# A change to a kernel

A Trainium2 kernel in Tile for eight cores. Each change is traced through the code before it is run; then its result is given, and at the end why.

## The inputs

From the reference program:

~~~python
D_MODEL = 1024
BATCH = 1
SEQ = 1024
DEPTH = 1
CHUNK = 64
A_HEADS = 8
A_KV_HEADS = 2
A_HEAD_DIM = 64
A_GROUP = A_HEADS // A_KV_HEADS
A_WINDOW = 128
A_WIN_CHUNKS = A_WINDOW // CHUNK
A_KEYS = A_WIN_CHUNKS * CHUNK
B_HEADS = 4
B_HEAD_DIM = 128
CONV_WIDTH = 4
PEER_HEADS = 8
N_KEYS = 128
N_EXPERTS = N_KEYS * N_KEYS
PEER_QUERY_DIM = 256
PEER_TOPK = 16
PEER_TOKEN_BLOCK = 128
LN_EPS = 1e-5
NORM_EPS = 1e-6
DN_ALPHA = (2 * DEPTH) ** 0.25
DN_BETA = (8 * DEPTH) ** -0.25
A_Q_W = A_HEADS * A_HEAD_DIM
A_KV_W = A_KV_HEADS * A_HEAD_DIM
B_W = B_HEADS * B_HEAD_DIM
MIX_WIDTH = A_Q_W + B_W
IN_WIDTHS = (A_Q_W, A_KV_W, A_KV_W, 3 * B_W, B_W, B_HEADS, B_HEADS)
IN_PROJ_W = sum(IN_WIDTHS)
IN_SPLITS = tuple(int(s) for s in np.cumsum(IN_WIDTHS)[:-1])
kernel_name = 'hybrid_swa_gdn_peer_deepnorm'
~~~

The reference program's inputs, by name, type and shape, before any split over the cores:

~~~text
x: bfloat16 [1, 1024, 1024]
ln_in_g: bfloat16 [1024]
ln_in_b: bfloat16 [1024]
w_in: bfloat16 [1, 1024, 2824]
conv_w: bfloat16 [1, 4, 1536]
a_sinks: bfloat16 [1, 8]
b_a_log: bfloat16 [1, 4]
b_dt_bias: bfloat16 [1, 4]
b_norm_w: bfloat16 [1, 128]
w_out: bfloat16 [1, 1024, 1024]
ln1_g: bfloat16 [1, 1024]
ln1_b: bfloat16 [1, 1024]
w_query: bfloat16 [1, 1024, 2048]
sub_keys: bfloat16 [1, 8, 2, 128, 128]
expert_u: bfloat16 [1, 16384, 1024]
expert_v: bfloat16 [1, 16384, 1024]
ln2_g: bfloat16 [1, 1024]
ln2_b: bfloat16 [1, 1024]
~~~

## The kernel

This version passes the check below. Parts that the changes do not touch are left out, as marked.

~~~python
import numpy as np
import ml_dtypes
import concourse.bass as bass
import concourse.tile as tile
from concourse import mybir
BF = mybir.dt.bfloat16
F16 = mybir.dt.float16
F32 = mybir.dt.float32
I32 = mybir.dt.int32
ACT = mybir.ActivationFunctionType
OP = mybir.AluOpType
AX = mybir.AxisListType
GROUPS = [list(range(8))]
ALPHA = 2.0 ** 0.25
LN_EPS = 1e-5
NORM_EPS = 1e-6
PAIRS = [(a, 16 // (a + 1)) for a in range(8)]
NCAND = sum(n for _, n in PAIRS) + 8
LEVELS = 6
def input_shard_spec():
    eight = ("core_a", "core_b", "hbm")
    return {"expert_u": (None, eight, None), "expert_v": (None, eight, None)}
# ... lines 23 to 65 left out
    idt = np.eye(128).astype(np.float16)
    idb = np.concatenate([np.eye(128), np.broadcast_to(np.repeat(np.arange(128), 2)[None, :], (128, 256))], axis=1).astype(ml_dtypes.bfloat16)
    return idt, idb, cb, off, cf, foff, ci, flag, mrow
def kernel(tc, ins, outs):
    nc = tc.nc
    V, S, G, T, D = nc.vector, nc.scalar, nc.gpsimd, nc.tensor, nc.sync
# ... lines 72 to 89 left out
    keep = tc.alloc_tile_pool(name="keep", bufs=1)
    ps = tc.alloc_tile_pool(name="ps", bufs=6, space=bass.MemoryType.PSUM)
    def pst(name, dt=F32, tag="p", n=512):
        return ps.tile([128, n if dt == F32 else 2 * n], dt, name=name, tag=tag, bufs={"p": 5, "q": 2, "w": 1}[tag])
    def fl(ap):
        return ap.rearrange("p a b -> p (a b)")
    uT = keep.tile([128, 16, 8, 128], BF, name="uT")
    hAll = keep.tile([128, 8, 8, 128], F16, name="hAll")
    wb = keep.tile([128, 8, 2056], BF, name="wb", tag="b1")
    wat = keep.tile([128, 8, 768], BF, name="wat", tag="b2")
    hT1 = keep.tile([128, 8, 128], F16, name="hT1")
    sel4 = keep.tile([128, 896], F16, name="sel4")
    idt = sel4[:, 384:512]
    idb = keep.tile([128, 384], BF, name="idb")
    identb = idb[:, 0:128]
    iota2 = idb[:, 128:384]
    mhalf = keep.tile([128, 16], F32, name="mhalf")
    one1 = keep.tile([128, 1], F32, name="one1")
    g2b = keep.tile([128, 2, 256], BF, name="g2b")
    epsl = keep.tile([128, 1], F32, name="epsl")
    G.memset(epsl[:], LN_EPS / ALPHA ** 2)
    skT = keep.tile([128, 16, 128], BF, name="skT")
    cf = keep.tile([128, cf_np.shape[1]], F32, name="cf")
    ci = keep.tile([128, 128], I32, name="ci")
    colv = keep.tile([128, 80], F32, name="colv")
    wt0 = keep.tile([128, 512], F16, name="wt0")
# ... lines 116 to 119 left out
    eps6 = keep.tile([128, 1], F32, name="eps6")
    G.memset(eps6[:], NORM_EPS)
    w1 = tc.alloc_tile_pool(name="w1", bufs=1)
    wa = tc.alloc_tile_pool(name="wa", bufs=1)
    xo = wa.tile([128, 1024], BF, name="xo")
    xh = wa.tile([64, 1024], BF, name="xh")
    vecs = wa.tile([128, 128], BF, name="vecs")
# ... lines 127 to 136 left out
    flag = w1.tile([128, 1], F32, name="flag")
    mrow = w1.tile([128, 1], F32, name="mrow")
    msk = w1.tile([128, 8], F32, name="msk")
    D.dma_start(out=flag[:], in_=flag_d[bass.ds(pid, 1), :, :].rearrange("o p f -> (o p) f"))
    def wload(t, c0, c1, base):
        D.dma_start(out=t[:, :, c0 - base:c1 - base], in_=w_in[:, c0:c1].rearrange("(k p) c -> p k c", p=128))
    wload(wb, 1280, 1792, 768)
    wload(wb, 2816, 2824, 768)
    small = w1.tile([128, 16], BF, name="small")
# ... lines 146 to 148 left out
    cb = w1.tile([128, cb_np.shape[1]], F16, name="cb")
# ... lines 150 to 158 left out
    nw = w1.tile([128, 128], BF, name="nw")
    D.dma_start(out=nw[:], in_=ins["b_norm_w"][0:1, :].to_broadcast([128, 128]))
    wo = w1.tile([128, 8, 1024], BF, name="wo")
    skn = w1.tile([128, 16, 128], BF, name="skn")
    D.dma_start(out=ci[:], in_=ci_d[:, :])
    D.dma_start(out=skn[:], in_=sk[:, :, :, :].rearrange("h p n c -> n (h p) c"))
    def uload(a, b):
        D.dma_start(out=uT[:, a:b, :, :].rearrange("p e k c -> p e (k c)"), in_=eu[128 * a:128 * b, :].rearrange("(e p) d -> p e d", p=128))
# ... lines 167 to 169 left out
    def C(k, a=0, n=128):
        return cb[:, off[k] + a:off[k] + a + n]
    def CF(k, a=0, n=128):
        return cf[:, foff[k] + a:foff[k] + a + n]
    def b4(ap, n=4):
        return ap.unsqueeze(1).to_broadcast([128, n, 128])
    def rsq(out, in_, eps, scale=1.0):
        n, m = out.shape[0], out.shape[1]
        V.tensor_scalar(out, in_, scale, eps, OP.mult, OP.add)
        V.reciprocal(out, out)
        S.activation(out, out, ACT.Sqrt)
    def stats(srcs, n, nm, pool, eps):
        st = pool.tile([n, len(srcs), 6], F32, name="st" + nm)
        mv = pool.tile([n, 2], F32, name="mv" + nm)
        rs = pool.tile([n, 1], F32, name="rs" + nm)
        nb = pool.tile([n, 1], F32, name="nb" + nm)
        for i in range(len(srcs)):
            V.bn_stats(st[:, i, :], srcs[i])
        V.bn_aggr(mv[:], fl(st[:]))
        rsq(rs[:], mv[:, 1:2], eps)
        V.scalar_tensor_tensor(nb[:], mv[:, 0:1], -1.0, rs[:], OP.mult, OP.mult)
        return mv, rs, nb
    ET = mybir.EngineType
    order = tc.manual_schedule(engines={ET.PE, ET.Activation, ET.DVE})
    order.__enter__()
    cp = (V.tensor_copy, S.copy)
    pwarm = pst("pwarm", tag="w")
    def warm(n):
        for _ in range(n):
            T.matmul(pwarm[:], wt0[:, 0:128], wt0[:], start=True, stop=True)
    def warms(n):
        for _ in range(n):
            T.matmul(pwarm[:, 0:128], wt0[:, 0:128], wt0[:, 0:128], start=True, stop=True)
    S.preload_act_table_set("sqrt_and_others")
    warm(8)
    xno = wa.tile([128, 1024], F16, name="xno")
    xnh = wa.tile([64, 1024], F16, name="xnh")
# ... lines 207 to 209 left out
    jk = wa.tile([64, 1024], BF, name="jk")
    sto = w1.tile([128, 2, 6], F32, name="sto")
    mvo = w1.tile([128, 2], F32, name="mvo")
    rso = w1.tile([128, 1], F32, name="rso")
    mvh = w1.tile([64, 4], F32, name="mvh")
# ... lines 215 to 223 left out
    dg = wa.tile([128, 12, 4, 128], BF, name="dg")
    BLK = [4, 5, 6, 7, 8, 9, 10, 11, 0, 1, 2, 3]
    def mkdg(b, eng):
        sc = colv[:, 32 + b:80:12].unsqueeze(2).to_broadcast([128, 4, 128])
        eng.tensor_tensor(dg[:, b, :, :], b4(identb), sc, OP.mult)
# ... lines 229 to 231 left out
    hT = w1.tile([128, 8, 192], F16, name="hT")
# ... lines 233 to 250 left out
    xc = wa.tile([128, 12, 131], F16, name="xc")
    pcs = {}
    def chan(n, eng=None):
        if n % 2 == 0:
            pcs[n // 2] = pst("pc")
        pc = pcs[n // 2]
        b = n % 2
        c0 = 128 * BLK[n]
        for k in range(8):
            T.matmul(pc[:, 131 * b:131 * (b + 1)], wb[:, k, c0:c0 + 128], hT[:, k, 61:192], start=k == 0, stop=k == 7)
        if eng:
            eng(fl(xc[:, n - 1:n + 1, :]), pc[:, 0:262])
    qkv = w1.tile([128, 12, 128], F16, name="qkv")
    zs = w1.tile([128, 512], F16, name="zs")
    def conv(g, half=None):
        if half != 1:
            pcs["cv"] = pst("pcv")
        pcv = pcs["cv"]
        for b in range(4):
            if half is not None and b // 2 != half:
                continue
            s = 4 * g + b
            for tp in range(4):
                T.matmul(pcv[:, 128 * b:128 * (b + 1)], xc[:, s, tp:tp + 128], dg[:, BLK[s], tp, :], start=tp == 0, stop=tp == 3)
        if half != 0:
            S.activation(fl(qkv[:, BLK[4 * g]:BLK[4 * g] + 4, :]), pcv[:], ACT.Silu)
    eg = w1.tile([128, 16], F32, name="eg")
    decT = w1.tile([128, 4, 128], F16, name="decT")
    ab = w1.tile([128, 8], F32, name="ab")
    gt = w1.tile([128, 8, 4], F32, name="gt")
    eal = w1.tile([128, 4], F32, name="eal")
    beta = w1.tile([128, 4], F32, name="beta")
    nbeta = w1.tile([128, 4], F32, name="nbeta")
    gu = wa.tile([128, 4, 128], F32, name="gu")
    gg = gt[:, 4, :]
    sq = wa.tile([128, 8, 128], F16, name="sq")
    ssq = w1.tile([128, 8], F32, name="ssq")
    rq = w1.tile([128, 8], F32, name="rq")
    fac = w1.tile([128, 24], F32, name="fac")
    qk = w1.tile([128, 4, 4, 128], F16, name="qk", tag="t4")
    wk = w1.tile([128, 4, 2, 128], F16, name="wk")
    kd = w1.tile([128, 4, 128], F16, name="kd")
    qkT = w1.tile([128, 4, 4, 128], F16, name="qkT")
    dgl = w1.tile([128, 2, 4, 128], F16, name="dgl")
    qa = w1.tile([128, 8, 128], F16, name="qa")
    G.memset(qa[:], 0.0)
    mT = w1.tile([128, 4, 128], F16, name="mT")
    inT = w1.tile([128, 4, 128], F16, name="inT")
    cnT = w1.tile([128, LEVELS, 4, 128], F16, name="cnT", tag="t8")
    dT = w1.tile([128, 4, 128], F16, name="dTl")
    dn = w1.tile([128, 4, 128], F16, name="dnl")
    ka = w1.tile([128, 192], F16, name="ka")
    va0 = w1.tile([128, 128], F16, name="va0")
    kk = w1.tile([128, 2, 192], F16, name="kk")
    va1 = w1.tile([64, 128], F16, name="va1")
    def l2s(o):
        V.tensor_tensor(sq[:, o:o + 4, :], qkv[:, o:o + 4, :], qkv[:, o:o + 4, :], OP.mult)
    def l2(o):
        V.tensor_reduce(ssq[:, o:o + 4], sq[:, o:o + 4, :], AX.X, OP.add)
        if o:
            S.activation(rq[:, o:o + 4], ssq[:, o:o + 4], ACT.Ln, bias=eps6[:])
            S.activation(rq[:, o:o + 4], rq[:, o:o + 4], ACT.Exp, scale=-0.5)
        else:
            V.tensor_scalar(rq[:, o:o + 4], ssq[:, o:o + 4], NORM_EPS, None, OP.add)
            G.tensor_tensor(rq[:, o:o + 4], rq[:, o:o + 4], mhalf[:, 0:4], OP.pow)
    def scl(dst, o, f):
        V.tensor_tensor(dst, qkv[:, o:o + 4, :], f.unsqueeze(2).to_broadcast([128, 4, 128]), OP.mult)
    def tr4(n, eng):
        pt = pst("pt", F16)
        for h in range(4):
            T.transpose(pt[:, 128 * h:128 * (h + 1)], qk[:, n, h, :], idt)
        eng(fl(qkT[:, n, :, :]), pt[:, 0:512])
# ... lines 323 to 331 left out
    S.activation(gt[:, 5, :], ab[:, 4:8], ACT.Exp, scale=-1.0)
    S.activation(gt[:, 2, :], gt[:, 1, :], ACT.Exp, scale=-1.0)
    S.activation(gt[:, 2, :], gt[:, 2, :], ACT.Ln, bias=one1[:])
    S.preload_act_table_set("silu_and_others")
    chan(1, V.tensor_copy)
    chan(2)
    chan(3, V.tensor_copy)
    V.scalar_tensor_tensor(gt[:, 3, :], gt[:, 0, :], 0.0, gt[:, 2, :], OP.max, OP.add)
    V.scalar_tensor_tensor(gt[:, 4, :], gt[:, 3, :], -1.0, eal[:], OP.mult, OP.mult)
    for h in range(4):
# ... lines 342 to 349 left out
    for h in range(4):
        T.matmul(pd[:, 128 * h:128 * (h + 1)], gu[:, h, :], CF("tri"), start=True, stop=True)
    S.preload_act_table_set("natural_log_exp_and_others")
    l2s(4)
    l2(4)
    V.tensor_scalar(gt[:, 5, :], gt[:, 5, :], 1.0, None, OP.add)
    V.reciprocal(beta[:], gt[:, 5, :])
    V.tensor_scalar(nbeta[:], beta[:], -1.0, None, OP.mult)
    V.tensor_scalar(gt[:, 6, :], beta[:], 2.0, None, OP.mult)
    V.tensor_tensor(mT[:], b4(idt), gt[:, 6, :].unsqueeze(2).to_broadcast([128, 4, 128]), OP.mult)
    S.activation(eg[:], pg[:, 0:16], ACT.Exp)
    S.activation(fl(decT[:]), pd[:], ACT.Exp)
    chan(4)
    pbb = pst("pbb")
    T.matmul(pbb[:], wt0[:, 0:128], fl(mT[:]), start=True, stop=True)
    chan(5, S.copy)
    scl(qk[:, 2, :, :], 4, rq[:, 4:8])
    V.tensor_tensor(qk[:, 3, :, :], pbb[:].rearrange("p (a b) -> p a b", a=4), decT[:], OP.mult)
    V.tensor_tensor(cnT[:, 0, :, :], qk[:, 3, :, :], b4(C("lv", 0)), OP.mult)
    tr4(2, S.copy)
    chan(6)
    pkk = pst("pkk")
    for h in range(4):
        T.matmul(pkk[:, 128 * h:128 * (h + 1)], qkT[:, 2, h, :], qkT[:, 2, h, :], start=True, stop=True)
    pk4 = pkk[:].rearrange("p (a b) -> p a b", a=4)
    V.tensor_tensor(dT[:], pk4, cnT[:, 0, :, :], OP.mult)
    V.tensor_tensor(dT[:], dT[:], b4(idt), OP.add)
    V.tensor_tensor(mT[:], pk4, qk[:, 3, :, :], OP.mult)
    V.tensor_tensor(cnT[:, 1, :, :], mT[:], b4(C("lv", 128)), OP.mult)
    V.tensor_tensor(fac[:, 12:16], rq[:, 4:8], beta[:], OP.mult)
    V.tensor_tensor(fac[:, 16:20], fac[:, 12:16], eg[:, 0:4], OP.mult)
    V.scalar_tensor_tensor(fac[:, 20:24], rq[:, 4:8], -1.0, eg[:, 4:8], OP.mult, OP.mult)
    chan(7, S.copy)
    S.preload_act_table_set("silu_and_others")
    chan(8)
    conv(1, 0)
    pt = pst("ptd", F16)
    for h in range(4):
        T.transpose(pt[:, 128 * h:128 * (h + 1)], dT[:, h, :], idt)
    S.copy(fl(dn[:]), pt[:, 0:512])
    conv(1, 1)
    G.tensor_tensor(kd[:], qkv[:, 4:8, :], fac[:, 20:24].unsqueeze(2).to_broadcast([128, 4, 128]), OP.mult)
    for c in range(2):
        G.tensor_tensor(dgl[:, c, :, :], b4(idt), eg[:, 8 + 4 * c:12 + 4 * c].unsqueeze(2).to_broadcast([128, 4, 128]), OP.mult)
    bia = C("bias", 0, 1536).rearrange("p (h e) -> p h e", h=8)
    G.tensor_scalar(bia[:, :, 0:64], bia[:, :, 0:64], mrow[:], None, OP.add)
    def f_qa(js):
        def f():
            if js[0] == 0:
                pcs["qa"] = pst("pq", tag="q")
            pq = pcs["qa"]
            for j in js:
                for k in range(8):
                    T.matmul(pq[:, 128 * j:128 * (j + 1)], wat[:, k, 128 * j:128 * (j + 1)], hT[:, k, 64:192], start=k == 0, stop=k == 7)
            if js[-1] == 3:
                S.activation(qa[0:64, 0:8:2, :], pq[0:64, :].rearrange("p (a b) -> p a b", a=4), ACT.Copy, scale=0.125)
                S.activation(qa[64:128, 1:8:2, :], pq[64:128, :].rearrange("p (a b) -> p a b", a=4), ACT.Copy, scale=0.125)
        return f
    def f_ka():
        pk = pst("pk", tag="q")
        for k in range(8):
            T.matmul(pk[:, 0:192], wat[:, k, 512:640], hT[:, k, :], start=k == 0, stop=k == 7)
        V.tensor_copy(ka[:], pk[:, 0:192])
    def f_va():
        pcs["va"] = pst("pva", tag="q")
        for k in range(8):
            T.matmul(pcs["va"][:, 0:128], hT[:, k, 0:128], wat[:, k, 640:768], start=k == 0, stop=k == 7)
        V.tensor_copy(va0[:], pcs["va"][:, 0:128])
    def f_vb():
        pvb = pst("pvb", tag="q")
        for k in range(8):
            T.matmul(pvb[0:64, 0:128], hT[:, k, 128:192], wat[:, k, 640:768], start=k == 0, stop=k == 7)
        V.tensor_copy(va1[:], pvb[0:64, 0:128])
    def f_z(n):
        if n == 0:
            pcs["z"] = pst("pz", tag="q")
        for k in range(4 * n, 4 * n + 4):
            T.matmul(pcs["z"][:], hT[:, k, 64:192], wb[:, k, 1536:2048], start=k == 0, stop=k == 7)
        if n:
            pass
    def f_wv(h0):
        for h in (h0, h0 + 1):
            S.activation(wk[:, h, 0, :], qkv[:, 8 + h, :], ACT.Copy, scale=nbeta[:, h:h + 1])
    def f_kbe():
        scl(wk[:, :, 1, :], 4, fac[:, 16:20])
    def f_q0():
        G.tensor_scalar(fac[:, 0:4], rq[:, 0:4], 128.0 ** -0.5, None, OP.mult)
        G.tensor_tensor(fac[:, 4:8], fac[:, 0:4], eg[:, 0:4], OP.mult)
        for n in range(2):
            G.tensor_tensor(qk[:, n, :, :], qkv[:, 0:4, :], fac[:, 4 * n:4 * n + 4].unsqueeze(2).to_broadcast([128, 4, 128]), OP.mult)
        G.tensor_tensor(inT[:], decT[:], b4(C("triT")), OP.mult)
    def f_cn(l):
        return lambda: V.tensor_tensor(cnT[:, l, :, :], mT[:], b4(C("lv", 128 * l)), OP.mult)
    fills = [[f_cn(2), lambda: chan(9, V.tensor_copy)], [f_cn(3), lambda: chan(10), lambda: chan(11, S.copy)],
             [lambda: conv(2, 0), f_cn(4)], [lambda: conv(2, 1), f_kbe],
             [f_qa((0,)), lambda: l2s(0), lambda: f_wv(0)], [f_qa((1,)), lambda: l2(0), lambda: f_wv(2)],
             [f_qa((2,)), f_cn(5), f_q0], [f_qa((3,))],
             [f_ka], [f_va]]
    cur = [(dT[:, 2 * g:2 * g + 2, :], dn[:, 2 * g:2 * g + 2, :]) for g in range(2)]
    for l in range(1, LEVELS):
        ys = []
        for g in range(2):
            py = pst("py")
            for h in range(2):
                T.matmul(py[:, 128 * h:128 * (h + 1)], cnT[:, l, 2 * g + h, :], cur[g][1][:, h, :], start=True, stop=False)
                T.matmul(py[:, 128 * h:128 * (h + 1)], idt, idt, start=False, stop=True)
            y = w1.tile([128, 2, 128], F16, name="y%d%d" % (g, l % 2))
            cp[g](fl(y[:]), py[:, 0:256])
            ys.append(y)
        for f in fills[2 * l - 2]:
            f()
        new = []
        for g in range(2):
            last = l == LEVELS - 1
            pn = pst("pn")
            for h in range(2):
                T.matmul(pn[:, 128 * h:128 * (h + 1)], ys[g][:, h, :], cur[g][0][:, h, :], start=True, stop=True)
                if not last:
                    T.matmul(pn[:, 256 + 128 * h:256 + 128 * (h + 1)], cur[g][0][:, h, :], ys[g][:, h, :], start=True, stop=True)
            nx = w1.tile([128, 2, 2, 128], F16, name="nx%d%d" % (g, l % 2))
            w = 256 if last else 512
            cp[g](nx[:].rearrange("p a b c -> p (a b c)")[:, 0:w], pn[:, 0:w])
            new.append((nx[:, 0, :, :], nx[:, 1, :, :]))
        cur = new
        for f in fills[2 * l - 1]:
            f()
    def f_kk():
        pk2 = pst("pk2", tag="q")
        for n in range(2):
            T.matmul(pk2[:, 192 * n:192 * (n + 1)], C("dup", 128 * n), ka[:], start=True, stop=True)
        S.copy(fl(kk[:]), pk2[:, 0:384])
    def DT(h):
        return cur[h // 2][0][:, h % 2, :]
    wa.release()
    wm = tc.alloc_tile_pool(name="wm", bufs=1, reuse_waits="tile")
    wkc = wm.tile([128, 4, 2, 128], F16, name="wkc")
    for hh in range(2):
        pw = pst("pw")
        for h in range(2):
            T.matmul(pw[:, 256 * h:256 * (h + 1)], DT(2 * hh + h), fl(wk[:, 2 * hh + h, :, :]), start=True, stop=True)
        cp[hh](wkc[:, 2 * hh:2 * hh + 2, :, :].rearrange("p a b c -> p (a b c)"), pw[:])
    S.preload_act_table_set("exp_and_others")
    aT = wm.tile([128, 2, 4, 128], F16, name="aT")
    a0 = wm.tile([128, 4, 128], F16, name="a0")
    b0 = wm.tile([128, 4, 128], F16, name="b0")
    def op_d(c):
        pa = pst("pa")
        T.matmul(pa[:], idt, fl(dgl[:, c, :, :]), start=True, stop=False, skip_group_check=True)
        return pa
    def op_a(c, l_, r_, dst, eng, pa=None):
        pa = pa or op_d(c)
        for h in range(4):
            T.matmul(pa[:, 128 * h:128 * (h + 1)], l_(h), r_(h), start=False, stop=True, skip_group_check=True)
        eng(dst, pa[:])
    r0, r1 = slice(0, 64), slice(64, 128)
    pa1 = op_d(1)
    f_vb()
    op_a(1, lambda h: wkc[r1, h, 1, :], lambda h: kd[r1, h, :], fl(aT[:, 1, :, :]), V.tensor_copy, pa1)
    pb = pst("pb")
    for h in range(4):
        T.matmul(pb[:, 128 * h:128 * (h + 1)], kd[r0, h, :], wkc[r0, h, 0, :], start=True, stop=True)
    S.copy(fl(b0[:]), pb[:])
    op_a(0, lambda h: kd[r0, h, :], lambda h: wkc[r0, h, 1, :], fl(a0[:]), V.tensor_copy)
    pbt = pst("pbt", tag="q")
    for h in range(4):
        T.matmul(pbt[:, 128 * h:128 * (h + 1)], kd[r1, h, :], wkc[r1, h, 0, :], start=h == 0, stop=False, skip_group_check=True)
    f_kk()
    atb = wm.tile([128, 1024], F16, name="atb", tag="ab2")
    for h in range(4):
        T.matmul(pbt[:, 128 * h:128 * (h + 1)], aT[:, 1, h, :], b0[:, h, :], start=False, stop=True, skip_group_check=True)
    S.copy(atb[:, 512:1024], pbt[:])
    for g in range(2):
        pat = pst("pat")
        for h in (2 * g, 2 * g + 1):
            T.matmul(pat[:, 128 * (h % 2):128 * (h % 2) + 128], a0[:, h, :], aT[:, 1, h, :], start=True, stop=True)
        cp[g](atb[:, 256 * g:256 * (g + 1)], pat[:, 0:256])
    sAll = hAll[:].rearrange("p r k t -> p r (k t)")
    with tc.collective(replica_groups=GROUPS, shared_outs=[sAll], sems=1) as cc:
        inc = cc.remote_dma_broadcast_einops(sAll, atb[:], remote_sem=cc.sems[0], repeat="R p f -> S p R f")
        cc.wait_inc(cc.sems[0], inc, acquire=[sAll])
    wqs = keep.tile([128, 8, 2048], BF, name="wqs", tag="b1")
    G.tensor_copy(wqs[:, :, 0:1], sAll[:, :, 0:1])
    for k in range(8):
        D.dma_start(out=wqs[:, k, :], in_=wq[128 * k:128 * (k + 1), :])
    nws = wm.tile([128, 128], F16, name="nws")
    zw = wm.tile([128, 4, 128], F16, name="zw")
    mx = wm.tile([128, 8], F32, name="mx")
    nmx = wm.tile([128, 8], F32, name="nmx")
    esk = wm.tile([128, 8], F32, name="esk")
    den = wm.tile([128, 8], F32, name="den")
    prT = wm.tile([128, 8, 128], F16, name="prT", tag="a2")
    prT2 = wm.tile([64, 8, 128], F16, name="prT2")
    yt = wm.tile([128, 1024], F16, name="yt")
    yT = wm.tile([128, 8, 128], F16, name="yT")
    mid = wm.tile([128, 8, 128], F16, name="mid")
    G.tensor_tensor(mid[:, 4:8, :], b4(idt), msk[:, 4:8].unsqueeze(2).to_broadcast([128, 4, 128]), OP.mult)
    G.tensor_tensor(mid[:, 1:4, :], b4(idt, 3), msk[:, 1:4].unsqueeze(2).to_broadcast([128, 3, 128]), OP.mult)
    b5m = wm.tile([128, 512], F16, name="b5m")
    G.tensor_scalar(b5m[:], sAll[:, 5, 512:1024], msk[:, 7:8], None, OP.mult)
    def f_u(e, eng=None):
        for m in range(2):
            pt = pst("pu", BF)
            for k in range(4):
                T.transpose(pt[:, 128 * k:128 * (k + 1)], uT[:, e, 4 * m + k, :], identb)
            (eng or cp[m])(fl(uT[:, e, 4 * m:4 * m + 4, :]), pt[:, 0:512])
    def f_ue(e, m, eng):
        pt = pst("pu", BF)
        for k in range(4):
            T.transpose(pt[:, 128 * k:128 * (k + 1)], uT[:, e, 4 * m + k, :], identb)
        return lambda: eng(fl(uT[:, e, 4 * m:4 * m + 4, :]), pt[:, 0:512])
    def f_uh(e, m, eng):
        f_ue(e, m, eng)()
    for g2 in range(4):
        p_ = pst("psc")
        h0 = 4 * (g2 // 2) + g2 % 2
        T.matmul(p_[:, 0:384], idt, bia[:, h0:h0 + 3:2, :], start=True, stop=False, skip_group_check=True)
        for u in range(2):
            h = h0 + 2 * u
            T.matmul(p_[:, 192 * u:192 * (u + 1)], qa[:, h, :], kk[:, h // 4, :], start=False, stop=True, skip_group_check=True)
        hs = slice(h0, h0 + 3, 2)
        V.tensor_reduce(mx[:, hs], p_[:, 0:384].rearrange("p (u e) -> p u e", u=2), AX.X, OP.max)
        V.tensor_tensor(mx[:, hs], mx[:, hs], small[:, hs], OP.max)
        V.tensor_scalar(nmx[:, hs], mx[:, hs], -1.0, None, OP.mult)
        if g2 == 0:
            pr = w1.tile([128, 8, 192], F16, name="pr", tag="t8")
        for u in range(2):
            h = h0 + 2 * u
            S.activation(pr[:, h, :], p_[:, 192 * u:192 * u + 192], ACT.Exp, bias=nmx[:, h:h + 1], accum_out=den[:, h:h + 1])
    V.tensor_tensor(esk[:], small[:, 0:8], nmx[:], OP.add)
    S.activation(esk[:], esk[:], ACT.Exp)
    f_z(0)
    f_z(1)
    kcT = wm.tile([128, 4, 128], F16, name="kcT")
    pkc = pst("pkc", tag="q")
    for h in range(4):
        T.matmul(pkc[:, 128 * h:128 * (h + 1)], wk[:, h, 1, :], DT(h), start=True, stop=True)
    V.tensor_copy(fl(kcT[:]), pkc[:])
    tr4(0, V.tensor_copy)
    pa0 = op_d(0)
    S.activation(zs[:], pcs["z"][:], ACT.Tanh, scale=0.5)
    op_a(0, lambda h: wkc[r0, h, 1, :], lambda h: kd[r0, h, :], fl(aT[:, 0, :, :]), S.copy, pa0)
    V.tensor_tensor(den[:], den[:], esk[:], OP.add)
    V.tensor_scalar(den[:], den[:], ALPHA, None, OP.mult)
    V.reciprocal(den[:], den[:])
    V.scalar_tensor_tensor(zs[:], zs[:], 1.0, pcs["z"][:], OP.add, OP.mult)
    pm = []
    def pm_gen():
        for n in range(2):
            p_ = pst("pm", tag="q")
            pm.append(p_)
            for j in range(4):
                T.matmul(p_[:], hT[:, 4 * n + j, 64:192], sel4[:, 384 - 128 * j:896 - 128 * j], start=j == 0, stop=False)
                yield
        for n in range(2):
            for k in range(4):
                T.matmul(pm[n][:], yT[:, k, :], wo[:, k, 512 * n:512 * (n + 1)], start=False, stop=False)
                yield
    pmg = pm_gen()
    def pmf(n):
        for _ in range(n):
            next(pmg, None)
    pt = pst("ptp", F16)
    for h in (0, 2, 1, 3, 4, 6, 5, 7):
        T.transpose(pt[:, 128 * h:128 * (h + 1)], pr[:, h, 0:128], idt)
    S.copy(fl(prT[:]), pt[:])
    pt = pst("ptp2", F16)
    for h in range(8):
        T.transpose(pt[0:64, 128 * h:128 * (h + 1)], pr[:, h, 128:192], idt)
    V.tensor_copy(fl(prT2[:]), pt[0:64, :])
    pqk = pst("pqk")
    for h in range(4):
        T.matmul(pqk[:, 128 * h:128 * (h + 1)], qkT[:, 2, h, :], qkT[:, 0, h, :], start=True, stop=True)
    V.tensor_tensor(inT[:], pqk[:].rearrange("p (a b) -> p a b", a=4), inT[:], OP.mult)
    tr4(1, S.copy)
    def f_pya():
        pya = pst("pya")
        for h in range(8):
            kv = h // 4
            T.matmul(pya[:, 64 * h:64 * h + 64], prT[:, h, :], va0[:, 64 * kv:64 * kv + 64], start=h == 0, stop=False, skip_group_check=True)
        for h in range(8):
            kv = h // 4
            T.matmul(pya[:, 64 * h:64 * h + 64], prT2[:, h, :], va1[:, 64 * kv:64 * kv + 64], start=False, stop=True, skip_group_check=True)
        return lambda: V.tensor_tensor(yt[:, 0:512].rearrange("p (h d) -> p h d", h=8), pya[:].rearrange("p (h d) -> p h d", h=8),
                                       den[:].unsqueeze(2).to_broadcast([128, 8, 64]), OP.mult)
    st = wm.tile([128, 3, 512], F16, name="sstate")
    a5 = wm.tile([128, 4, 128], F16, name="a5n")
    a4 = wm.tile([128, 4, 128], F16, name="a4n")
    yc = wm.tile([128, 512], F16, name="yc")
    cc_ = wm.tile([128, 512], F16, name="ccomp")
    def X(r, a=0, n=512):
        return sAll[:, r, a:a + n]
    def B(r, a=0, n=512):
        return sAll[:, r, 512 + a:512 + a + n]
    def stR(r):
        return B(0) if r == 1 else st[:, r - 2, :]
    psel = pst("psel", tag="w")
    pY, pC = pst("pY", tag="q"), pst("pC", tag="q")
    pS = {}
    def mm(out, l_, r_, start=False, stop=False):
        T.matmul(out, l_, r_, start=start, stop=stop, skip_group_check=True)
    def heads(out, l_, r_, hs=range(4), stop=True, o=0):
        for h in hs:
            c = slice(128 * h, 128 * (h + 1))
            mm(out[:, 128 * h - o:128 * (h + 1) - o], l_[:, c], r_[:, c], stop=stop)
    def scanB(r):
        pS[r] = [pst("pS"), pst("pS")]
        for g in range(2):
            mm(pS[r][g][:, 0:256], idt, B(r, 256 * g, 256), start=True)
    def scan(r):
        for g in range(2):
            heads(pS[r][g], X(r), stR(r), (2 * g, 2 * g + 1), o=256 * g)
            cp[g](stR(r + 1)[:, 256 * g:256 * (g + 1)], pS[r][g][:, 0:256])
    mm(pY[:], mid[:, 5, :], b4(idt), start=True)
    mm(pC[:], mid[:, 4, :], b4(idt), start=True)
    scanB(1)
    scan(1)
    pA5, pA4 = pst("pA5", F16), pst("pA4", F16)
    for h in range(4):
        T.transpose(pA5[:, 128 * h:128 * (h + 1)], X(5, 128 * h, 128), idt)
    S.activation(fl(a5[:]), pA5[:, 0:512], ACT.Copy, scale=msk[:, 7:8])
    for h in range(4):
        T.transpose(pA4[:, 128 * h:128 * (h + 1)], X(4, 128 * h, 128), idt)
    V.tensor_copy(fl(a4[:]), pA4[:, 0:512])
    mm(pY[:], mid[:, 6, :], X(5))
    scanB(2)
    scan(2)
    heads(pY, fl(a5[:]), X(6))
    for g in range(2):
        cp[g](yc[:, 256 * g:256 * (g + 1)], pY[:, 256 * g:256 * (g + 1)])
    scanB(3)
    mm(psel[:], mid[:, 1, :], B(0), start=True)
    scan(3)
    mm(psel[:], mid[:, 7, :], B(6))
    heads(pC, fl(a4[:]), yc)
    for g in range(2):
        cp[g](cc_[:, 256 * g:256 * (g + 1)], pC[:, 256 * g:256 * (g + 1)])
    heads(psel, X(6), b5m, stop=False)
    heads(psel, yc, B(4), stop=False)
    for r, src in ((2, stR(2)), (3, stR(3)), (6, B(5))):
        mm(psel[:], mid[:, r, :], src)
    pS1 = [pst("pS1"), pst("pS1")]
    for g in range(2):
        mm(pS1[g][:, 0:256], idt, b0[:, 2 * g:2 * g + 2, :], start=True)
    G.tensor_scalar(nws[:], nw[:], 0.5 / ALPHA, None, OP.mult)
    G.tensor_tensor(zw[:], zs[:].rearrange("p (h d) -> p h d", h=4), b4(nws[:]), OP.mult)
    so = wm.tile([128, 2, 512], F16, name="so")
    vn = wm.tile([128, 512], F16, name="vn")
    heads(psel, cc_, stR(4))
    pvn = [pst("pvn"), pst("pvn")]
    for g in range(2):
        T.matmul(pvn[g][:, 0:256], idt, wkc[:, 2 * g:2 * g + 2, 0, :], start=True, stop=False, skip_group_check=True)
    def f_psk(m, eng):
        pt = pst("psk", BF)
        for n in range(8):
            T.transpose(pt[:, 128 * n:128 * (n + 1)], skn[:, 8 * m + n, :], identb)
        return lambda: eng(fl(skT[:, 8 * m:8 * m + 8, :]), pt[:])
    f_yt = f_pya()
    for g in range(2):
        cp[g](so[:, 0, 256 * g:256 * (g + 1)], psel[:, 256 * g:256 * (g + 1)])
    S.preload_act_table_set("sqrt_and_others") if 0 else None
    f_yt()
    for g in range(2):
        for h in range(2):
            hh = 2 * g + h
            T.matmul(pS1[g][:, 128 * h:128 * (h + 1)], aT[:, 0, hh, :], so[:, 0, 128 * hh:128 * (hh + 1)], start=False, stop=True, skip_group_check=True)
        cp[g](so[:, 1, 256 * g:256 * (g + 1)], pS1[g][:, 0:256])
    for c in range(2):
        r = slice(64 * c, 64 * c + 64)
        for hh in range(4):
            hs = slice(128 * hh, 128 * (hh + 1))
            o_ = slice(128 * (hh % 2), 128 * (hh % 2) + 128)
            T.matmul(pvn[hh // 2][r, o_], kcT[:, hh, r], so[:, c, hs], start=False, stop=True, skip_group_check=True)
        if c == 0:
            pmf(2)
    for g in range(2):
        cp[g](vn[:, 256 * g:256 * (g + 1)], pvn[g][:, 0:256])
    pwarm = pst("pwarm", tag="w")
    pot = [pst("pot"), pst("pot")]
    for c in range(2):
        r = slice(64 * c, 64 * c + 64)
        for hh in range(4):
            T.matmul(pot[hh // 2][r, 128 * (hh % 2):128 * (hh % 2) + 128], qkT[:, 1, hh, r], so[:, c, 128 * hh:128 * (hh + 1)], start=hh % 2 == 0, stop=False, skip_group_check=True)
    pt = pst("pyT", F16)
    for k in range(4):
        T.transpose(pt[:, 128 * k:128 * (k + 1)], yt[:, 128 * k:128 * (k + 1)], idt)
    S.preload_act_table_set("sqrt_and_others")
    S.copy(fl(yT[:, 0:4, :]), pt[:, 0:512])
    for hh in range(4):
        T.matmul(pot[hh // 2][:, 128 * (hh % 2):128 * (hh % 2) + 128], inT[:, hh, :], vn[:, 128 * hh:128 * hh + 128], start=False, stop=True, skip_group_check=True)
    osq = wm.tile([128, 128], F32, name="osq")
    oss = wm.tile([128, 4], F32, name="oss")
    oz = wm.tile([128, 512], F32, name="oz", tag="ab2")
    for g in range(2):
        V.tensor_tensor(oz[:, 256 * (1 - g):256 * (1 - g) + 256], pot[1 - g][:, 0:256], fl(zw[:])[:, 256 * (1 - g):256 * (1 - g) + 256], OP.mult) if g == 0 else None
        for h in (2 * g, 2 * g + 1):
            S.activation(osq[:], pot[g][:, 128 * (h % 2):128 * (h % 2) + 128], ACT.Square, accum_out=oss[:, h:h + 1])
    V.tensor_tensor(oz[:, 0:256], pot[0][:, 0:256], fl(zw[:])[:, 0:256], OP.mult)
    pmf(14)
    V.tensor_scalar(oss[:], oss[:], 1.0 / 128, NORM_EPS, OP.mult, OP.add)
    V.reciprocal(oss[:], oss[:])
    S.activation(oss[:], oss[:], ACT.Sqrt)
    for h in range(2):
        V.tensor_scalar(yt[:, 512 + 128 * h:640 + 128 * h], oz[:, 128 * h:128 * (h + 1)], oss[:, h:h + 1], None, OP.mult)
        S.activation(yt[:, 768 + 128 * h:896 + 128 * h], oz[:, 256 + 128 * h:384 + 128 * h], ACT.Copy, scale=oss[:, 2 + h:3 + h])
    pts = [pst("pyT2", F16), pst("pyT2", F16)]
    for k in range(4):
        T.transpose(pts[k // 2][:, 128 * (k % 2):128 * (k % 2) + 128], yt[:, 512 + 128 * k:640 + 128 * k], idt)
    for g in range(2):
        cp[g](fl(yT[:, 4 + 2 * g:6 + 2 * g, :]), pts[g][:, 0:256])
    f_uh(0, 0, V.tensor_copy)
    f_uh(0, 1, V.tensor_copy)
    for c0, w in ((0, 512), (512, 512)):
        for k in range(4, 8):
            T.matmul(pm[c0 // 512][:, c0 % 512:c0 % 512 + w], yT[:, k, :], wo[:, k, c0:c0 + w], start=False, stop=k == 7)
    e0, e1 = f_psk(0, V.tensor_copy), f_psk(1, S.copy)
    mv1, rs1, nb1 = stats([pm[0][:], pm[1][:]], 128, "1", wm, LN_EPS / ALPHA ** 2)
    hn1 = wm.tile([128, 1024], F16, name="hn1", tag="a2")
    warm(5)
    V.tensor_scalar(hn1[:, 0:512], pm[0][:], mv1[:, 0:1], rs1[:], OP.subtract, OP.mult)
    S.activation(hn1[:, 512:1024], pm[1][:], ACT.Identity, bias=nb1[:], scale=rs1[:])
    pts = [pst("ph1", F16), pst("ph1", F16)]
    for k in range(8):
        T.transpose(pts[k // 5][:, 128 * (k % 5):128 * (k % 5) + 128], hn1[:, 128 * k:128 * (k + 1)], idt)
    for k in range(8):
        src = pts[k // 5][:, 128 * (k % 5):128 * (k % 5) + 128]
        if k < 5:
            V.tensor_scalar(hT1[:, k, :], src, colv[:, 16 + k:17 + k], colv[:, 24 + k:25 + k], OP.mult, OP.add)
        else:
            S.activation(hT1[:, k, :], src, ACT.Identity, bias=colv[:, 24 + k:25 + k], scale=colv[:, 16 + k:17 + k])
    with tc.collective(replica_groups=GROUPS, shared_outs=[sAll], sems=1) as cc:
        inc = cc.remote_dma_broadcast_einops(sAll, fl(hT1[:]), remote_sem=cc.sems[0], repeat="R p f -> S p R f")
        cc.wait_inc(cc.sems[0], inc, acquire=[sAll])
    e0()
    e1()
    pq0 = pst("pqq")
    for k in (0, 1, 5, 2, 6, 3, 7, 4):
        for n in range(4):
            T.matmul(pq0[:, 128 * n:128 * (n + 1)], wqs[:, k, 128 * n:128 * (n + 1)], hT1[:, k, :], start=k == 0 and n == 0, stop=k == 4, skip_group_check=True)
    order.__exit__(None, None, None)
    wm.release()
    w1.release()
    w2 = tc.alloc_tile_pool(name="w2", bufs=1, reuse_waits="tile")
    vs = w2.tile([128, 16, 1024], BF, name="vs", tag="vs")
    gs = w2.tile([128, 8, 16, 128], BF, name="gs", tag="gs")
    tk = w2.tile([128, 8192], F32, name="tk", tag="gr")
    pos = [0]
    def carve(words, dt, pat=None, **kw):
        a = tk[:, pos[0]:pos[0] + words]
        pos[0] += words
        if dt != F32:
            a = a.bitcast(dt)
        return a.rearrange(pat, **kw) if pat else a
    qT = carve(1024, F16, "p (a b) -> p a b", a=16)
    sp = carve(2048, F32, "p (a b) -> p a b", a=16)
    def scores(m):
        pq = pst("pss", tag="q")
        for n in range(4):
            T.matmul(pq[:, 128 * n:128 * (n + 1)], qT[:, 4 * m + n, :], skT[:, 4 * m + n, :], start=True, stop=True)
        V.scalar_tensor_tensor(sp[:, 4 * m:4 * m + 4, :].bitcast(I32), pq[:].bitcast(I32).rearrange("p (a b) -> p a b", a=4), -128, b4(ci[:]), OP.bitwise_and, OP.bitwise_or)
    order = tc.manual_schedule(engines={ET.PE, ET.Activation, ET.DVE})
    order.__enter__()
    v16 = carve(256, F32, "p (a b) -> p a b", a=16)
    sp2 = carve(512, F32, "p (a b) -> p a b", a=4)
    def top16(m):
        for n in range(4 * m, 4 * m + 4):
            V.max(v16[:, n, 0:8], sp[:, n, :])
            V.match_replace(sp2[:, n % 4, :], v16[:, n, 0:8], sp[:, n, :], -3.0e38)
            V.max(v16[:, n, 8:16], sp2[:, n % 4, :])
    for m in range(4):
        pq = pst("pqq") if m else pq0
        for n in range(4 if m else 0):
            c0 = 128 * (4 * m + n)
            for k in range(8):
                T.matmul(pq[:, 128 * n:128 * (n + 1)], wqs[:, k, c0:c0 + 128], hT1[:, k, :], start=k == 0, stop=k == 7)
        S.copy(fl(qT[:, 4 * m:4 * m + 4, :]), pq[:])
        if m:
            scores(m - 1)
            top16(m - 1)
    act = keep.tile([128, 16, 1024], BF, name="act", tag="b1")
    ohb = keep.tile([128, 6, 1024], BF, name="ohb", tag="b2")
# ... lines 830 to 840 left out
    def sgroup(n):
        for i, hf in groups[gd[0]:gd[0] + n]:
            pu = pst("pSu")
            for k in range(8):
                T.matmul(pu[:], uT[:, i, k, :], hAll[:, 4 * hf:4 * hf + 4, k, :], start=k == 0, stop=k == 7)
            S.activation(act[:, i, 512 * hf:512 * (hf + 1)], pu[:], ACT.Gelu)
        gd[0] += n
# ... lines 848 to 861 left out
    cidi = carve(8 * NCAND, I32, "p (a b) -> p a b", a=8)
    for eng, dst, A, B in ((G, cid, i1m, xx[:, :, 1, :]), (V, cand, vv[:, :, 0, :], vv[:, :, 1, :])):
        o = 0
        for a, n in PAIRS:
            eng.tensor_tensor(dst[:, :, o:o + n], A[:, :, a:a + 1].to_broadcast([128, 8, n]), B[:, :, 0:n], OP.add)
            o += n
        eng.tensor_tensor(dst[:, :, o:o + 8], A[:, :, 8:16], B[:, :, 0:1].to_broadcast([128, 8, 8]), OP.add)
# ... lines 869 to 893 left out
    pt = pst("psel", tag="q")
    for n in range(3):
        T.transpose(pt[:, 128 * n:128 * (n + 1)], sel[:, n, :], CF("ident"))
    selT = keep.tile([128, 3, 128], BF, name="selT")
    V.tensor_copy(fl(selT[:]), pt[:, 0:384])
    sgroup(1)
    NB = 8
# ... lines 901 to 905 left out
        def sl(n):
            return selT[:, n, t0:t0 + NB].rearrange("p (a t) -> p a t", t=2).unsqueeze(2).to_broadcast([128, NB // 2, 128, 2])
# ... lines 908 to 919 left out
    gr = w2.tile([128, 8, 16, 128], BF, name="gr", tag="gr")
# ... lines 921 to 924 left out
    TPS = [32, 32, 24, 24, 16]
    NP = len(TPS)
    T0 = [sum(TPS[:n]) for n in range(NP)]
    psob = w2.tile([128, 8192], BF, name="pso", tag="gs")
# ... lines 929 to 940 left out
    def gmul(n, i0, i1):
        t = slice(T0[n], T0[n] + TPS[n])
        for r in range(0, 8, 4):
            a_ = act4[:, i0:i1, r:r + 4, t].rearrange("p i r t -> p r i t")
            V.tensor_tensor(a_, a_, gr[:, r:r + 4, i0:i1, t], OP.mult)
# ... lines 946 to 960 left out
    def ftr(n):
        m = 4 * TPS[n]
        py = pst("pfy", tag="q")
        for j in range(2):
            T.matmul(py[0:m, 128 * j:128 * (j + 1)], fst["y"][:, m * j:m * (j + 1)], idt, start=True, stop=True)
        st = w2.tile([128, 6], F32, name="stf%d" % n)
        mv = w2.tile([128, 2], F32, name="mvf%d" % n)
        V.bn_stats(st[0:m, :], py[0:m, 0:256])
        V.bn_aggr(mv[0:m, :], st[0:m, :])
        V.scalar_tensor_tensor(mv[0:m, 1:2], mv[0:m, 0:1], mv[0:m, 0:1], mv[0:m, 1:2], OP.mult, OP.add)
        fst["mv"], fst["py"] = mv, py
    def fout(n):
        D.dma_start(out=od[4 * T0[n]:4 * (T0[n] + TPS[n])], in_=fin[n])
    def fln(n):
        tp = TPS[n]
        m = 4 * tp
        pf, py, mv = fst["pf"], fst["py"], fst["mv"]
        T.matmul(pf[0:m, 256:258], CF("comb")[0:m, 0:m], mv[0:m, :], start=True, stop=True)
        ms = w2.tile([128, 4], F32, name="msf%d" % n)
# ... lines 980 to 1024 left out
~~~

## The check

Each version is built for the chip and then run in the instruction-level simulator with its race detector on. The run must end, and the outputs must be finite and agree with the reference within bounds. A version can fail by a data race, a semaphore race, a deadlock, NaN or inf, wrong values, a read of memory that it has not written, or a refusal by the build. The simulator fills memory that was never written with NaN and refuses most reads of bytes that still belong to an earlier tile. Tile gives a tile its slot at its first write; tiles of one tag take their slots in the order in which the code first writes them, while other ready work may be reordered; a deadlock over slots is found when the kernel is built.

## Change 1, to the kernel above

~~~diff
--- before.py
+++ after.py
@@ -451,10 +451,14 @@
         for g in range(2):
             py = pst("py")
             for h in range(2):
-                T.matmul(py[:, 128 * h:128 * (h + 1)], cnT[:, l, 2 * g + h, :], cur[g][1][:, h, :], start=True, stop=False)
-                T.matmul(py[:, 128 * h:128 * (h + 1)], idt, idt, start=False, stop=True)
+                T.matmul(py[:, 128 * h:128 * (h + 1)], cnT[:, l, 2 * g + h, :], cur[g][1][:, h, :], start=True, stop=g == 0)
+                if g:
+                    T.matmul(py[:, 128 * h:128 * (h + 1)], idt, idt, start=False, stop=True)
             y = w1.tile([128, 2, 128], F16, name="y%d%d" % (g, l % 2))
-            cp[g](fl(y[:]), py[:, 0:256])
+            if g:
+                S.copy(fl(y[:]), py[:, 0:256])
+            else:
+                V.tensor_tensor(y[:], py[:, 0:256].rearrange("p (a b) -> p a b", a=2), b4(idt, 2), OP.add)
             ys.append(y)
         for f in fills[2 * l - 2]:
             f()
@@ -544,8 +548,7 @@
     mid = wm.tile([128, 8, 128], F16, name="mid")
     G.tensor_tensor(mid[:, 4:8, :], b4(idt), msk[:, 4:8].unsqueeze(2).to_broadcast([128, 4, 128]), OP.mult)
     G.tensor_tensor(mid[:, 1:4, :], b4(idt, 3), msk[:, 1:4].unsqueeze(2).to_broadcast([128, 3, 128]), OP.mult)
-    b5m = wm.tile([128, 512], F16, name="b5m")
-    G.tensor_scalar(b5m[:], sAll[:, 5, 512:1024], msk[:, 7:8], None, OP.mult)
+    zc = wm.tile([128, 512], F16, name="zc")
     def f_u(e, eng=None):
         for m in range(2):
             pt = pst("pu", BF)
@@ -597,9 +600,8 @@
         for n in range(2):
             p_ = pst("pm", tag="q")
             pm.append(p_)
-            for j in range(4):
-                T.matmul(p_[:], hT[:, 4 * n + j, 64:192], sel4[:, 384 - 128 * j:896 - 128 * j], start=j == 0, stop=False)
-                yield
+            T.matmul(p_[:], idt, hres[:, 512 * n:512 * (n + 1)], start=True, stop=False)
+            yield
         for n in range(2):
             for k in range(4):
                 T.matmul(pm[n][:], yT[:, k, :], wo[:, k, 512 * n:512 * (n + 1)], start=False, stop=False)
@@ -619,8 +621,13 @@
     pqk = pst("pqk")
     for h in range(4):
         T.matmul(pqk[:, 128 * h:128 * (h + 1)], qkT[:, 2, h, :], qkT[:, 0, h, :], start=True, stop=True)
-    V.tensor_tensor(inT[:], pqk[:].rearrange("p (a b) -> p a b", a=4), inT[:], OP.mult)
     tr4(1, S.copy)
+    hres = wm.tile([128, 1024], F16, name="hres", tag="a2")
+    def f_res():
+        pt = pst("pres", F16)
+        for k in range(8):
+            T.transpose(pt[:, 128 * k:128 * (k + 1)], hT[:, k, 64:192], idt)
+        return lambda: V.tensor_copy(hres[:], pt[:])
     def f_pya():
         pya = pst("pya")
         for h in range(8):
@@ -642,62 +649,74 @@
         return sAll[:, r, 512 + a:512 + a + n]
     def stR(r):
         return B(0) if r == 1 else st[:, r - 2, :]
-    psel = pst("psel", tag="w")
     pY, pC = pst("pY", tag="q"), pst("pC", tag="q")
     pS = {}
     def mm(out, l_, r_, start=False, stop=False):
         T.matmul(out, l_, r_, start=start, stop=stop, skip_group_check=True)
-    def heads(out, l_, r_, hs=range(4), stop=True, o=0):
+    def heads(out, l_, r_, hs=range(4), stop=True, o=0, start=False):
         for h in hs:
             c = slice(128 * h, 128 * (h + 1))
-            mm(out[:, 128 * h - o:128 * (h + 1) - o], l_[:, c], r_[:, c], stop=stop)
+            mm(out[:, 128 * h - o:128 * (h + 1) - o], l_[:, c], r_[:, c], stop=stop, start=start and h == hs[0])
+    def pair(nm, add):
+        p_ = [pst(nm), pst(nm)]
+        mm(p_[1][:, 0:256], idt, add(1), start=True)
+        return p_
+    def evict(dst, p_, add):
+        V.tensor_tensor(dst[:, 0:256], p_[0][:, 0:256], add(0), OP.add)
+        S.copy(dst[:, 256:512], p_[1][:, 0:256])
+    def addB(r):
+        return lambda g: B(r, 256 * g, 256)
     def scanB(r):
-        pS[r] = [pst("pS"), pst("pS")]
-        for g in range(2):
-            mm(pS[r][g][:, 0:256], idt, B(r, 256 * g, 256), start=True)
+        pS[r] = pair("pS", addB(r))
     def scan(r):
         for g in range(2):
-            heads(pS[r][g], X(r), stR(r), (2 * g, 2 * g + 1), o=256 * g)
-            cp[g](stR(r + 1)[:, 256 * g:256 * (g + 1)], pS[r][g][:, 0:256])
+            heads(pS[r][g], X(r), stR(r), (2 * g, 2 * g + 1), o=256 * g, start=g == 0)
+        evict(stR(r + 1), pS[r], addB(r))
+    def toSel(f):
+        for g in range(2):
+            f(g, psel[g])
+    def pick(r, src, start=False):
+        toSel(lambda g, p_: mm(p_[:, 0:256], mid[:, r, :], src[:, 256 * g:256 * (g + 1)], start=start))
+    def apply(l_, r_):
+        toSel(lambda g, p_: heads(p_, l_, r_, (2 * g, 2 * g + 1), o=256 * g))
     mm(pY[:], mid[:, 5, :], b4(idt), start=True)
     mm(pC[:], mid[:, 4, :], b4(idt), start=True)
     scanB(1)
+    V.scalar_tensor_tensor(zc[:].rearrange("p (a b) -> p a b", a=4), X(6).rearrange("p (a b) -> p a b", a=4), msk[:, 7:8], b4(mid[:, 6, :]), OP.mult, OP.add)
     scan(1)
     pA5, pA4 = pst("pA5", F16), pst("pA4", F16)
     for h in range(4):
         T.transpose(pA5[:, 128 * h:128 * (h + 1)], X(5, 128 * h, 128), idt)
-    S.activation(fl(a5[:]), pA5[:, 0:512], ACT.Copy, scale=msk[:, 7:8])
+    S.copy(fl(a5[:]), pA5[:, 0:512])
     for h in range(4):
         T.transpose(pA4[:, 128 * h:128 * (h + 1)], X(4, 128 * h, 128), idt)
     V.tensor_copy(fl(a4[:]), pA4[:, 0:512])
-    mm(pY[:], mid[:, 6, :], X(5))
     scanB(2)
     scan(2)
-    heads(pY, fl(a5[:]), X(6))
-    for g in range(2):
-        cp[g](yc[:, 256 * g:256 * (g + 1)], pY[:, 256 * g:256 * (g + 1)])
+    heads(pY, fl(a5[:]), zc)
+    S.copy(yc[:], pY[:])
+    psel = [pst("psel", tag="w"), pst("psel")]
+    pick(1, B(0), start=True)
     scanB(3)
-    mm(psel[:], mid[:, 1, :], B(0), start=True)
     scan(3)
-    mm(psel[:], mid[:, 7, :], B(6))
+    pick(7, B(6))
     heads(pC, fl(a4[:]), yc)
-    for g in range(2):
-        cp[g](cc_[:, 256 * g:256 * (g + 1)], pC[:, 256 * g:256 * (g + 1)])
-    heads(psel, X(6), b5m, stop=False)
-    heads(psel, yc, B(4), stop=False)
-    for r, src in ((2, stR(2)), (3, stR(3)), (6, B(5))):
-        mm(psel[:], mid[:, r, :], src)
-    pS1 = [pst("pS1"), pst("pS1")]
-    for g in range(2):
-        mm(pS1[g][:, 0:256], idt, b0[:, 2 * g:2 * g + 2, :], start=True)
+    S.copy(cc_[:], pC[:])
+    S.preload_act_table_set("sqrt_and_others")
+    V.tensor_tensor(inT[:], pqk[:].rearrange("p (a b) -> p a b", a=4), inT[:], OP.mult)
+    apply(yc, B(4))
+    apply(zc, B(5))
+    for r in (2, 3):
+        pick(r, stR(r))
     G.tensor_scalar(nws[:], nw[:], 0.5 / ALPHA, None, OP.mult)
     G.tensor_tensor(zw[:], zs[:].rearrange("p (h d) -> p h d", h=4), b4(nws[:]), OP.mult)
     so = wm.tile([128, 2, 512], F16, name="so")
     vn = wm.tile([128, 512], F16, name="vn")
-    heads(psel, cc_, stR(4))
-    pvn = [pst("pvn"), pst("pvn")]
-    for g in range(2):
-        T.matmul(pvn[g][:, 0:256], idt, wkc[:, 2 * g:2 * g + 2, 0, :], start=True, stop=False, skip_group_check=True)
+    apply(cc_, stR(4))
+    def addV(g):
+        return wkc[:, 2 * g:2 * g + 2, 0, :]
+    b0f = fl(b0[:])
+    pS1 = pair("pS1", lambda g: b0f[:, 256 * g:256 * (g + 1)])
     def f_psk(m, eng):
         pt = pst("psk", BF)
         for n in range(8):
@@ -705,24 +724,25 @@
         return lambda: eng(fl(skT[:, 8 * m:8 * m + 8, :]), pt[:])
     f_yt = f_pya()
     for g in range(2):
-        cp[g](so[:, 0, 256 * g:256 * (g + 1)], psel[:, 256 * g:256 * (g + 1)])
-    S.preload_act_table_set("sqrt_and_others") if 0 else None
+        cp[g](so[:, 0, 256 * g:256 * (g + 1)], psel[g][:, 0:256])
     f_yt()
     for g in range(2):
         for h in range(2):
             hh = 2 * g + h
-            T.matmul(pS1[g][:, 128 * h:128 * (h + 1)], aT[:, 0, hh, :], so[:, 0, 128 * hh:128 * (hh + 1)], start=False, stop=True, skip_group_check=True)
-        cp[g](so[:, 1, 256 * g:256 * (g + 1)], pS1[g][:, 0:256])
+            mm(pS1[g][:, 128 * h:128 * (h + 1)], aT[:, 0, hh, :], so[:, 0, 128 * hh:128 * (hh + 1)], start=hh == 0, stop=True)
+    evict(so[:, 1, :], pS1, lambda g: b0f[:, 256 * g:256 * (g + 1)])
+    f_ev = f_res()
+    pvn = pair("pvn", addV)
     for c in range(2):
         r = slice(64 * c, 64 * c + 64)
         for hh in range(4):
             hs = slice(128 * hh, 128 * (hh + 1))
             o_ = slice(128 * (hh % 2), 128 * (hh % 2) + 128)
-            T.matmul(pvn[hh // 2][r, o_], kcT[:, hh, r], so[:, c, hs], start=False, stop=True, skip_group_check=True)
-        if c == 0:
-            pmf(2)
-    for g in range(2):
-        cp[g](vn[:, 256 * g:256 * (g + 1)], pvn[g][:, 0:256])
+            T.matmul(pvn[hh // 2][r, o_], kcT[:, hh, r], so[:, c, hs], start=c == 0 and hh == 0, stop=True, skip_group_check=True)
+    evict3 = lambda a: a.rearrange("p (a b) -> p a b", a=2)
+    V.tensor_tensor(evict3(vn[:, 0:256]), evict3(pvn[0][:, 0:256]), addV(0), OP.add)
+    S.copy(vn[:, 256:512], pvn[1][:, 0:256])
+    f_ev()
     pwarm = pst("pwarm", tag="w")
     pot = [pst("pot"), pst("pot")]
     for c in range(2):
@@ -732,7 +752,6 @@
     pt = pst("pyT", F16)
     for k in range(4):
         T.transpose(pt[:, 128 * k:128 * (k + 1)], yt[:, 128 * k:128 * (k + 1)], idt)
-    S.preload_act_table_set("sqrt_and_others")
     S.copy(fl(yT[:, 0:4, :]), pt[:, 0:512])
     for hh in range(4):
         T.matmul(pot[hh // 2][:, 128 * (hh % 2):128 * (hh % 2) + 128], inT[:, hh, :], vn[:, 128 * hh:128 * hh + 128], start=False, stop=True, skip_group_check=True)
@@ -744,7 +763,7 @@
         for h in (2 * g, 2 * g + 1):
             S.activation(osq[:], pot[g][:, 128 * (h % 2):128 * (h % 2) + 128], ACT.Square, accum_out=oss[:, h:h + 1])
     V.tensor_tensor(oz[:, 0:256], pot[0][:, 0:256], fl(zw[:])[:, 0:256], OP.mult)
-    pmf(14)
+    pmf(10)
     V.tensor_scalar(oss[:], oss[:], 1.0 / 128, NORM_EPS, OP.mult, OP.add)
     V.reciprocal(oss[:], oss[:])
     S.activation(oss[:], oss[:], ACT.Sqrt)
~~~

### Trace

1. The hunks, in order.
 - LEVELS loop: `py` for g=0 loses the `idt` matmul. A DVE add of `b4(idt, 2)` replaces it.
 - `b5m` leaves and `zc` [128,512] F16 enters (1024 B for 1024 B).
 - `pm_gen`: four matmuls per `pm` become one on `hres`.
 - The `inT` product moves later. `hres` takes tag "a2", and `f_res` takes a "p" bank.
 - Scan and selection: `psel` becomes two banks (tags "w" and "p"). `pair`/`evict` put the addend of g=0 on DVE. The a5/zc algebra changes, and yc and cc_ use a single copy.
 - `pS1` and `so`: same pair form, with `start=hh == 0`.
 - `pvn`: pair form, with `start=c == 0 and hh == 0`. `pmf(2)` is removed and `f_ev()` added.
 - The Sqrt preload moves, and `pmf(14)` becomes `pmf(10)`.

2. LEVELS loop. For g=0, h=0 and h=1 each have `start=True, stop=True`. The second start clears the bank's bits, not its data, and nothing accumulates into h=0 afterwards. DVE reads one PSUM input `py[:, 0:256]` viewed as [128,2,128] and one SBUF broadcast, and writes F16 SBUF. Both shapes are [128,2,128]. For g=1, start then `idt` with start=False is the old pair. The sum is unchanged.

3. Does the zc algebra hold? Before, pY was mid5 + mid6·X5 + msk7·X5·X6. Now `a5` is unscaled and zc = msk7·X6 + mid6, so a5ᵀ·zc = msk7·X5·X6 + msk6·X5. For psel, zcᵀ·B5 = msk7·X6ᵀB5 + msk6·B5 replaces both the `b5m` term and the r=6 pick. The picks r=1,2,3,7, `apply(yc, B(4))` and `apply(cc_, stR(4))` remain. `zc` is fully written by `V.scalar_tensor_tensor(zc[:]...)` before `heads(pY, fl(a5[:]), zc)`. The terms match one for one.

4. Scan banks. `pair` writes p_[1] columns 0:256 with start=True, and the two heads of g=1 accumulate. For g=0, h=0 has `start and h == hs[0]` = True with M=128, so all four quadrants are cleared. h=1 has start=False on columns 128:256, where the bits are clear, and overwrites. `evict` adds `B(r, 0, 256)` into columns 0:256. The middle trip r=2 is alike: stR(3)=st[:,1,:]. At r=3, stR(4)=st[:,2,:], the last of three rows. Closed by the 128-partition start.

5. psel: `pick(1, B(0), start=True)` starts each of the two banks over all partitions on columns 0:256. Every later write accumulates there, and offset o=256 for g=1 maps heads 2,3 to 0:256. Both copies read `psel[g][:, 0:256]`. Correct.

6. Could "p" (five slots) deadlock? `pqk` now lives until after cc_.
 - First trip: pqk, pS[1], pS[0], pA5, pA4 make five. The next pS waits only on the earlier evicts, which precede it on DVE and ACT.
 - r=3: pqk, psel[1] and two pS make four.
 - Later: psel[1], pS1[1], pya, then pS1[0].
 - Then pres, pvn[1], pvn[0] plus the two pS1 make five. pot waits on the pS1 evicts, and pyT on the vn copies, `f_ev` or older releases.
 None of those releases needs a later PE instruction. No cycle.

7. `inT` moved: its product is still ahead of the `pot` matmuls that read `inT[:, hh, :]`. pqk's bank is not given out before that read. The Sqrt preload now follows the Tanh and Exp activations, and only copies stand between it and Square/Sqrt.

8. `hres` shares "a2" with prT and hn1. prT's last readers are the pya matmuls in `f_pya()`. `hres` is first written in `f_ev()`, later in the code. hn1 is first written after `pm` is complete, and `pm` is hres's only reader. Sizes are all 2048 B. `f_res` transposes eight blocks of hT[:, k, 64:192] into one F16 bank of 2048 B, matching the old shifted-identity product. `pm_gen` yields 2 + 8 = 10 times, and `pmf(10)` runs all ten.

9. pS1 and so: hh=0 starts pS1[0] with a 128-column lhsT `aT[:, 0, hh, :]`, hh=1 overwrites the clear columns, and hh=2,3 accumulate on b0. Sound.

10. pvn does not have that shape: its outputs are `pvn[hh // 2][r, o_]` with r of 64 partitions. By hand for pvn[0]:
 - c=0, hh=0: partitions 0:64, columns 0:128, start=True. On trn2, by the Trainium skill's PSUM page, a start clears the bank's bits only on the 32-partition quadrants written, here quadrants 0 and 1.
 - c=0, hh=1: columns 128:256, bits clear, overwritten. Fine.
 - c=1, hh=0: partitions 64:128, `start=c == 0 and hh == 0` is False. Quadrants 2 and 3 of this bank have had no start for this tile.
 - c=1, hh=1: same, columns 128:256.
 Does anything else write pvn[0] there first? `pair` issues `mm(p_[1][:, 0:256], idt, add(1), start=True)` only for p_[1]. The removed loop started both with `idt` over 128 partitions. For pvn[1], c=1 accumulates on the addend as intended. For pvn[0], rows 64:128 have no initialiser.

11. What do those quadrants hold? The slot's earlier "p" tiles near this point are pS, psel[1], pya and the like: fp32 matmul outputs over 128 partitions covering columns 0:256, so their bits are set. Only an F16 transpose as the last user (pA5, pA4) would leave the bits clear, and those two banks lie many tiles back among five slots. With bits set, c=1 adds the old tile's data into pvn[0][64:128, 0:256]. Slot ordering only ensures the earlier readers are done; it does not clear bits. `skip_group_check=True` drops the group check here.

12. How is it met? The accumulation at c=1, hh=0 reads bytes still written by the previous tile of that bank, which the simulator refuses. Were that accumulate not counted as a read, vn rows 64:128 of heads 0,1 would carry an old tile's numbers through `inT` into pot and the outputs: finite and wrong.

13. Remaining place: `V.tensor_tensor(evict3(vn[:, 0:256]), ..., addV(0), OP.add)` has shape [128,2,128] throughout and one PSUM input, so it is legal. DVE reads pvn[0] after all four writes.

14. Weighing: every other hunk closes. The missing start on quadrants 2 and 3 of pvn[0] does not depend on a race. The forecast is a failure as an accumulating access onto another tile's leftover PSUM data, with wrong values as the next likeliest form.

Verdict before the run: it reads memory that it has not written, or goes out of bounds (chance of passing: 5 in 100).

### Result

The version read memory that it had not written, or went out of bounds.

~~~text
concourse.bass_interp.WorkerFailure: Worker process crashed during simulation: 1 (exit code 1), 2 (exit code 1), 3 (exit code 1), 4 (exit code 1), 5 (exit code 1), 6 (exit code 1), 7 (exit code 1), 8 (exit code 1)
Worker 1 raised RuntimeError: Attempt to read data for psum tensor pvn_1067 (id: 82) accessed memory that's potentially conflicting with
- pS1_1030 (line 93, id: 79)
(The other workers' errors are in this exception's `raised`, and on stderr.)
~~~

## Trying a fix

Steps 10 to 12 found it: the message's pvn_1067 (id 82) is likely `pvn[0]`, whose partitions 64:128 have no start, so c=1 accumulates onto bytes of pS1_1030 (line 93, id 79). Columns 0:256 there need one start, at c=1, hh=0.

~~~diff
--- before.py
+++ after.py
@@ -739,5 +739,5 @@
             hs = slice(128 * hh, 128 * (hh + 1))
             o_ = slice(128 * (hh % 2), 128 * (hh % 2) + 128)
-            T.matmul(pvn[hh // 2][r, o_], kcT[:, hh, r], so[:, c, hs], start=c == 0 and hh == 0, stop=True, skip_group_check=True)
+            T.matmul(pvn[hh // 2][r, o_], kcT[:, hh, r], so[:, c, hs], start=hh == 0, stop=True, skip_group_check=True)
     evict3 = lambda a: a.rearrange("p (a b) -> p a b", a=2)
     V.tensor_tensor(evict3(vn[:, 0:256]), evict3(pvn[0][:, 0:256]), addV(0), OP.add)
~~~

With `start=hh == 0`, each c starts `pvn[0]` on its own 64 partitions, two whole quadrants; hh=1 then overwrites clear columns 128:256. The c=1 start leaves rows 0:64 alone, as the `pot` loop already relies on. `pvn[1]` still accumulates on its addend. No tile or instruction is added. The risk is a later fault that this crash hid, such as in the use of `hres`. Chance of passing: 88 in 100.

The patched version passed the check.

The pass confirms that the missing start was the fault; the likely risk named in the forecast, a hidden fault at `hres`, did not appear. The patch cures the fault: two further quadrants get their start, with no order added and no part of the change given up. The check does not prove each hunk on its own, and the patched version was not run on a chip. The printed lines show no other place to mend.

## Why change 1 failed

The deciding rule is in the Trainium skill's PSUM page: on trn2 a start clears the written bits of the bank only on the 32-partition quadrants that the matmul writes. Before the change, `T.matmul(pvn[g][:, 0:256], idt, ...)` started both banks over all 128 rows, so the later half-height matmuls needed no start of their own.

A chip would be harmed: the `pS1` matmuls left the bits of those quadrants set over columns 0:256, so it adds that tile's values into `vn` rows 64:128 of heads 0 and 1, with no error (not run).

The trace in hindsight. The forecast was right, and by the real cause. Step 10 decided it by running `c` and `hh` by hand and noticing that rows 64:128 of `pvn[0]` get no start; step 12 named the refused accumulate.

Step 6 counts both `pS1` banks as still held beside `pres` and the two `pvn`. The message shows the refused `pvn` tile, by the code `pvn[0]`, in a bank that `pS1` had held, so the five were not all live together; its conclusion that no cycle exists stands. Step 11's list of transposes, "(pA5, pA4)", leaves out `pres`, also F16 and tag "p", but `pres` stays live until `f_ev()`, after the `pvn` matmuls, so its bank cannot be the one reused.

The result settles the previous owner that step 11 left open, and it bears out step 12's first form, a refused read, over its second, finite wrong values. The pass with one start flag changed supports the conclusions of steps 3, 8 and 9 on the algebra, `hres` and `pS1`.

To carry over. When a full-height seeding matmul is removed and the start flag moves to matmuls that write partition slices, check that every 32-partition quadrant which they write in each bank gets a start, or its columns a VectorE memset to 0, before its first accumulate.
